# A change to a kernel

A Trainium2 kernel in raw Bass. Each change is traced through the code before it is run; then its result is given, and at the end why.

## The inputs

From the reference program:

~~~python
D_MODEL = 1024
BATCH = 1
SEQ = 256
DEPTH = 4
N_MIXERS = 3
N_LAYERS_A = (DEPTH + 2) // 3
N_LAYERS_B = (DEPTH + 1) // 3
N_LAYERS_C = DEPTH // 3
A_HEADS = 8
A_DK = 128
A_DV = 128
A_QK_W = A_HEADS * A_DK
A_V_W = A_HEADS * A_DV
A_CONV = 4
A_CHUNK = 64
A_IN_W = 2 * A_QK_W + 2 * A_V_W + 2 * A_HEADS
B_DH = 64
B_HEADS = D_MODEL // (2 * B_DH)
B_BLOCK = 128
REL_BUCKETS = 32
REL_MAX_DIST = 128
C_CHUNK = 128
C_HALF = 2 * D_MODEL
C_GROUPS = 8
C_GW = C_HALF // C_GROUPS
N_EXPERTS = 16
N_GROUPS = 4
EXPERTS_PER_GROUP = N_EXPERTS // N_GROUPS
TOP_K = 2
D_EXPERT = 512
DN_ALPHA = (2 * DEPTH) ** 0.25
DN_BETA = (8 * DEPTH) ** -0.25
EPS = 1e-5
kernel_name = "hybrid_deltanet_diffattn_gmlp_groupmoe"
_drawn_inputs = setup_inputs
def setup_inputs(seed: int = 0) -> dict:
    key = jax.random.key(seed)
    ks = iter(jax.random.split(key, 40))
    f32 = jnp.float32
    def nrm(shape, scale):
        return jax.random.normal(next(ks), shape, f32) * scale
    def gain(shape):
        return 1.0 + nrm(shape, 0.02)
    nA, nB, nC = N_LAYERS_A, N_LAYERS_B, N_LAYERS_C
    a_decay = jax.random.uniform(next(ks), (nA, A_HEADS), f32, 1.0, 16.0)
    dt = jnp.exp(jax.random.uniform(next(ks), (nA, A_HEADS), f32, math.log(1e-3), math.log(1e-1)))
    return {
        "x": nrm((BATCH, SEQ, D_MODEL), 1.0),
        "ln_mix_g": gain((DEPTH, D_MODEL)),
        "ln_mix_b": nrm((DEPTH, D_MODEL), 0.02),
        "ln_ffn_g": gain((DEPTH, D_MODEL)),
        "ln_ffn_b": nrm((DEPTH, D_MODEL), 0.02),
        "a_w_in": nrm((nA, D_MODEL, A_IN_W), D_MODEL ** -0.5),
        "a_conv": nrm((nA, A_CONV, 2 * A_QK_W + A_V_W), A_CONV ** -0.5),
        "a_a_log": jnp.log(a_decay),
        "a_dt_bias": dt + jnp.log(-jnp.expm1(-dt)),
        "a_norm_g": gain((nA, A_DV)),
        "a_w_out": nrm((nA, A_V_W, D_MODEL), A_V_W ** -0.5 * DN_BETA),
        "b_w_in": nrm((nB, D_MODEL, 3 * D_MODEL), D_MODEL ** -0.5),
        "b_lambda": nrm((nB, 4, B_DH), 0.1),
        "b_norm_g": gain((nB, 2 * B_DH)),
        "b_w_out": nrm((nB, D_MODEL, D_MODEL), D_MODEL ** -0.5 * DN_BETA),
        "rel_bias": nrm((REL_BUCKETS, B_HEADS), 0.2),
        "c_w_in": nrm((nC, D_MODEL, 2 * C_HALF), D_MODEL ** -0.5),
        "c_ln_g": gain((nC, C_HALF)),
        "c_ln_b": nrm((nC, C_HALF), 0.02),
        "c_w_s": nrm((nC, C_GROUPS, C_CHUNK, C_CHUNK), C_CHUNK ** -0.5),
        "c_b_s": gain((nC, C_GROUPS, C_CHUNK)),
        "c_w_out": nrm((nC, C_HALF, D_MODEL), C_HALF ** -0.5 * DN_BETA),
        "w_router": nrm((D_MODEL, N_EXPERTS), D_MODEL ** -0.5),
        "router_bias": nrm((N_EXPERTS,), 0.01),
        "e_w1": nrm((DEPTH, N_EXPERTS, D_MODEL, D_EXPERT), D_MODEL ** -0.5),
        "e_w3": nrm((DEPTH, N_EXPERTS, D_MODEL, D_EXPERT), D_MODEL ** -0.5),
        "e_w2": nrm((DEPTH, N_EXPERTS, D_EXPERT, D_MODEL), D_EXPERT ** -0.5 * DN_BETA),
    }
def setup_inputs(seed=0):
    import zlib
    import numpy as np
    out = dict(_drawn_inputs(seed))
    spreads = {}
    factors = {'a_norm_g': 2.977, 'b_norm_g': 3.091, 'c_ln_g': 21.365, 'c_ln_b': 46.419, 'c_b_s': 14.085}
    for name, (base, spread) in spreads.items():
        noise = np.random.default_rng([zlib.crc32(name.encode()), seed]).standard_normal(out[name].shape)
        drawn = base * np.exp(spread * noise) if base else spread * noise
        out[name] = __import__('jax').numpy.asarray(drawn.astype(out[name].dtype))
    for name, factor in factors.items():
        out[name] = (out[name] * factor).astype(out[name].dtype)
    return out
~~~

## The kernel

This version passes the check below. Parts that the changes do not touch are left out, as marked.

~~~python
import math
from contextlib import ExitStack
import concourse.bass as bass
from concourse import mybir
F32 = mybir.dt.float32
ACT = mybir.ActivationFunctionType
ALU = mybir.AluOpType
AX = mybir.AxisListType.X
P = 128
D = 1024
SEQ = 256
TT = SEQ // P
KC = D // P
# ... lines 14 to 16 left out
E = 16
# ... lines 18 to 47 left out
class Turns:
# ... lines 49 to 51 left out
    def take(self, bank, *key):
        self.at[key] = (bank, self.count[bank])
        self.count[bank] += 1
# ... lines 55 to 57 left out
def plan(kinds, with_moe, w):
# ... lines 59 to 62 left out
        for tt in range(TT):
# ... lines 64 to 73 left out
    for i, kind in enumerate(kinds):
# ... lines 75 to 136 left out
        else:
# ... lines 138 to 150 left out
            for nh in range(2):
                for tt in range(TT):
                    turns.take(4 + 2 * tt + nh, "y", i, tt, nh)
                for kh in range(2):
                    unit(wout[kh * 1024:(kh + 1) * 1024, nh * 512:(nh + 1) * 512].rearrange("(k p) n -> p k n", p=P),
# ... lines 156 to 175 left out
def place_units(units):
# ... lines 177 to 179 left out
    def put(key, src, slot, after):
        times[slot] += 2 if src is None and (key[2] < 4 or slot == HALVES) else 1
# ... lines 182 to 184 left out
    for src, last in units:
# ... lines 186 to 192 left out
        for slot, after in free + [(EARLY, None), (LATE, None)]:
            put((i,) + waiting.pop(0), None, slot, after)
        free = []
        for p in range(E // 2):
            for step, part in enumerate(((0, 1), (2, 3), None, (4,), (5,))):
                if part is None:
# ... lines 199 to 207 left out
def trunk(nc, w, out, kinds=ALL_KINDS, with_moe=True):
# ... lines 209 to 211 left out
    with ExitStack() as ctx:
        def sb(name, shape):
            return ctx.enter_context(nc.sbuf_tensor(name, shape, F32))
        def sem(name):
            return ctx.enter_context(nc.semaphore(name))
        ring = [sb(f"ring{s}", [P, 8, 512]) for s in range(SLOTS)]
        early_slot = sb("early_slot", [P, UNIT])
        H = sb("H", [P, TT, D])
# ... lines 220 to 259 left out
        mv = sb("mv", [P, TT, 2])
        rs = sb("rs", [P, 4, TT])
# ... lines 262 to 267 left out
        before = sb("before", [P, 2, 8 + E])
# ... lines 269 to 322 left out
        XH = view(0, TT, D)
# ... lines 324 to 336 left out
        m_h = bB[:, 0:512]
        xc = view(9728, KC, XC)
        xr = [y_] + [work[:, 9728 + 2 * XC + c * D:9728 + 2 * XC + (c + 1) * D] for c in range(3)]
        bank = [ctx.enter_context(nc.psum_tensor(f"bank{b}", [P, 512], F32)) for b in range(8)]
        filled = [sem(f"filled{b}") for b in range(8)]
        drained = [sem(f"drained{b}") for b in range(8)]
        slot_in = [sem(f"slot_in{s}") for s in range(SLOTS + 3)]
        params_in = sem("params_in")
        masks_in = sem("masks_in")
        ident_in = sem("ident_in")
        rows_for_cols = sem("rows_for_cols")
        x_ready = [sem(f"x_ready{tt}") for tt in range(TT)]
        first_in = [sem(f"first_in{c}") for c in range(4)]
        rows_in = sem("rows_in")
        rows_scaled = sem("rows_scaled")
        rel_out = sem("rel_out")
        toep_in = sem("toep_in")
        cpar_in = sem("cpar_in")
        consts_set = sem("consts_set")
        var_ready = sem("var_ready")
# ... lines 357 to 362 stand in the diff
        spots_ready = sem("spots_ready")
        rows_out = sem("rows_out")
        rows_back = sem("rows_back")
        selb_step = sem("selb_step")
        silu_h = sem("silu_h")
        x_scaled = sem("x_scaled")
        x_moved = sem("x_moved")
        baton = sem("baton")
        weights_read = sem("weights_read")
        tap_ready = sem("tap_ready")
        silu_qkv = sem("silu_qkv")
        squares = sem("squares")
        rnorm = sem("rnorm")
        qk_normed = sem("qk_normed")
        ab_exp = sem("ab_exp")
        ab_mid = sem("ab_mid")
        gcol_ready = sem("gcol_ready")
        gexp = sem("gexp")
        gate_ready = sem("gate_ready")
        egb_ready = sem("egb_ready")
# ... lines 383 to 420 left out
        def wait_data(eng, *key):
            b, n = at[key]
            eng.wait_ge(filled[b], n + 1)
            return bank[b]
        def wait_copy(eng, *key):
            b, n = at[key]
            eng.wait_ge(drained[b], n + 1)
        def reads(j, tt, c, hg):
            return 6 * j + 2 * (2 * tt + c - 1) + hg + 1
        def emptied(ins, *key):
            ins.then_inc(drained[at[key][0]], 1)
# ... lines 432 to 436 left out
        def _(sp):
            def load(s, src):
                sp.dma_start(ring[s][:, :, :], src).then_inc(slot_in[s], 16)
            def load_expert(s, i, p, q, skip=()):
                if q < 4:
                    e, m = p * 2 + q // 2, 4 * (q % 2)
                    flat_slot = [x[:, c * 2048:(c + 1) * 2048] for x in pieces[s] for c in range(2 // len(pieces[s]))]
                    parts = [(flat_slot[n], w[name][i, e].rearrange("(p m) n -> p m n", p=P)[:, m:m + 4, :]) for n, name in enumerate(("e_w1", "e_w3"))]
                else:
                    src = w["e_w2"][i, p * 2 + q % 2].rearrange("(p m) n -> p m n", p=P)
                    share = 4 // len(pieces[s])
                    parts = [(piece, src[:, c * share:(c + 1) * share, :]) for c, piece in enumerate(pieces[s])]
                for c, (piece, src) in enumerate(parts):
# ... lines 450 to 469 left out
            for tt in range(TT):
                sp.dma_start(H[:, tt, :], w["x"][0, tt * P:(tt + 1) * P, :]).then_inc(x_ready[tt], 16)
            brought = 0
            halves_key = {key[0]: key for key, src, slot, after in loads if slot == HALVES and after[0] == "gathered"}
            for key, src, slot, after in loads:
                if key == 1:
                    sp.wait_ge(rows_for_cols, N_ROWS)
                if after is not None and after[0] == "moe" and after[1] == brought:
# ... lines 478 to 481 left out
                if after is not None:
# ... lines 483 to 486 left out
                if src is None and slot == HALVES and after[0] == "gathered":
                    load_expert(slot, *key, (1,))
                elif src is None:
                    load_expert(slot, *key)
                    if slot == LATE and after is None:
# ... lines 492 to 500 left out
            for tt in range(TT):
                sp.wait_ge(h_ready, 2 * (2 * n_layers - (0 if with_moe else n_layers)) + tt + 1)
                sp.dma_start(out[0, tt * P:(tt + 1) * P, :], H[:, tt, :]).then_inc(out_done, 16)
# ... lines 504 to 509 left out
        last_phase = phases[-1][0]
# ... lines 511 to 513 left out
        def _(pool):
# ... lines 515 to 522 left out
            for tt in range(TT):
                pool.tensor_scalar(H[:, tt, :], H[:, tt, :], ALPHA, None, ALU.mult).then_inc(h_ready, 1)
            ph = 0
            def residual(phase, which, i):
                nonlocal ph
                ph += 1
                pool.wait_ge(rows_in, 32 * ph)
                if phase == last_phase:
                    return
                own.then(pool.tensor_scalar(gB[:, :], gB[:, :], ALPHA, None, ALU.mult))
                pool.tensor_scalar(bB[:, :], bB[:, :], ALPHA, None, ALU.mult).then_inc(rows_scaled, 1)
                if which and with_moe:
                    pool.wait_ge(spots_ready, i + 1)
                    for n in range(2):
                        for tt in range(TT):
                            pool.indirect_dma_start(choice_rows, bass.IndirectOffsetOnAxis(ap=spots[:, n * TT + tt:n * TT + tt + 1], axis=0),
                                                    XH[:, tt, :], None).then_inc(rows_out, 16)
                    return
                pool.wait_ge(rows_scaled, ph)
                own.wait()
                if not which:
# ... lines 544 to 550 stand in the diff
                                                    gB[:, :].rearrange("t (p k) -> t k p", k=KC), ALU.mult))
                    else:
                        own.then(pool.tensor_tensor(H[:, tt, :], H[:, tt, :], gB[:, :], ALU.mult))
                own.wait()
                for tt in range(TT):
                    pool.tensor_tensor(H[:, tt, :], H[:, tt, :], bB[:, :], ALU.add).then_inc(h_ready, 1)
            def delta(i, j):
                for n in range(8):
                    src = (qT if n < 4 else kT)[:, 2 * (n % 4):2 * (n % 4) + 2, :]
                    pool.wait_ge(silu_qkv, 18 * j + 2 * n + 2)
                    if n >= 2:
                        wait_data(pool, "ss", i, n - 2)
                    pool.tensor_tensor(sq[n % 2].rearrange("p (a b) -> p a b", a=2), src, src, ALU.mult).then_inc(squares, 1)
                for tt in range(TT):
                    for hg in range(2):
                        pool.wait_ge(egb_ready, 4 * j + 2 * tt + hg + 1)
                        wait_data(pool, "qk", i, tt)
                        sl = qT[:, 4 * hg:4 * hg + 4, tt * P:(tt + 1) * P]
                        pool.tensor_tensor(sl, sl, half(EGB, hg), ALU.mult).then_inc(qdec, 1)
                def gate_gain(tt, nh):
# ... lines 571 to 614 left out
        def _(act):
# ... lines 616 to 625 left out
            for dst, src in rows:
                act.dma_start(dst, src).then_inc(rows_for_cols, 16)
# ... lines 628 to 630 left out
                small.append((wab[:, j, :, :], w["a_w_in"][j][:, 4096:4112].rearrange("(k p) n -> p k n", p=P)))
                small.append((alog[:, j, :], bcast(w["a_a_log"][j], HEADS)))
                small.append((dtb[:, j, :], bcast(w["a_dt_bias"][j], HEADS)))
                small.append((angb[:, j, :], bcast(w["a_norm_g"][j], P)))
            small.append((lamb[:, :, :].rearrange("p a b -> p (a b)"), bcast(w["b_lambda"], 256)))
            small.append((bngb[:, :], bcast(w["b_norm_g"], P)))
            small.append((wr[:, :, 0:E], w["w_router"].rearrange("(p k) n -> p k n", p=P)))
            small.append((rbias[:, :], bcast(w["router_bias"], E)))
            assert 16 * (len(small) + 1) == N_PARAMS
            for dst, src in small:
                act.dma_start(dst, src).then_inc(params_in, 16)
            act.wait_ge(consts_set, 5)
            act.dma_start(rel33[0:REL_BUCKETS, :], w["rel_bias"]).then_inc(params_in, 16)
            def ht_chunks(phase):
                for k in range(0, KC, 2):
                    ps = wait_data(act, "ht", phase, k)
                    c = (0 if phase % 2 else 2) * 32 + (phase - 1) // 2 * 8 + k
                    emptied(a(HT[:, k, :], ps[:, 0:SEQ], ACT.Identity, scale=lncols[:, c:c + 1],
                              bias=lncols[:, c + 32:c + 33]), "ht", phase, k)
            ln_count = 0
# ... lines 651 to 657 stand in the diff
                    ts = slice(n, n + 1) if parts == TT else slice(0, TT)
# ... lines 659 to 664 stand in the diff
                a(ssq[:, 2, tt, :], ssq[:, 0, tt, :], ACT.Sqrt, bias=epsc[:, 0:1], scale=1.0 / P).then_inc(rms_ready, 1)
            def heads_out_T(i, tt, dst):
                ps = wait_data(act, "oT", i, tt, 0)
                emptied(a(dst(tt)[:, 0:4, :], wide(ps[:, :]), ACT.Copy), "oT", i, tt, 0)
            def delta(i, j, nn):
                def rates():
                    act.wait_ge(params_in, N_PARAMS)
                    emptied(a(abr[:, 0:2, :, :].rearrange("p k t h -> p t k h"),
                              wait_data(act, "ab", i)[:, 0:32].rearrange("p (t k h) -> p t k h", t=TT, k=2), ACT.Copy), "ab", i)
                    act.wait_ge(ab_mid, 2 * j + 1)
                    own.link(a(abr[:, 4, :, :], abr[:, 3, :, :], ACT.Exp, scale=-1.0))
                    own.then(a(abr[:, 5, :, :], abr[:, 1, :, :], ACT.Exp, scale=-1.0))
                    own.then(a(abr[:, 4, :, :], abr[:, 4, :, :], ACT.Ln, bias=1.0))
                    a(gsc[:, 7, 0, :], alog[:, j, :], ACT.Exp).then_inc(ab_exp, 1)
                def rel_rows():
                    emptied(a(relrow[:, :], wait_data(act, "relrow")[0:HEADS, 0:TOEP], ACT.Copy), "relrow")
                    wait_copy(act, "relrow")
                    act.dma_start(scratch, relrow[:, :]).then_inc(rel_out, 16)
                def silu(c):
                    wait_copy(act, "conv", i, c)
                    dst = (qT, kT)[c // 8][:, c % 8, :]
                    a(dst, cv[c % 4], ACT.Silu).then_inc(silu_qkv, 1)
                def tap(c):
                    ps = wait_data(act, "conv", i, c)
                    if c < 16:
                        if c >= 4:
                            act.wait_ge(silu_qkv, 18 * j + c - 3)
                        dst = cv[c % 4]
                    else:
                        dst = vT[:, c - 16, :]
                    a(dst, ps[:, 0:SEQ], ACT.Copy, scale=convcols[:, j, 72 + c:73 + c]).then_inc(tap_ready, 1)
# ... lines 696 to 703 left out
                for c in range(16, 24):
# ... lines 705 to 709 left out
                    emptied(a(lnr[n % 2], ps[:, :], ACT.Ln, bias=epsc[:, 1:2]), "ss", i, n)
                    wait_copy(act, "ss", i, n)
                    a(lnr[n % 2], lnr[n % 2], ACT.Exp, scale=-0.5).then_inc(rnorm, 1)
# ... lines 713 to 720 left out
                own.then(a(gsc[:, 4, :, :], gsc[:, 0, :, :], ACT.Exp))
                a(gsc[:, 5, :, :], gsc[:, 3, :, :], ACT.Exp).then_inc(gexp, 1)
                for tt in range(TT):
                    for hg in range(2):
# ... lines 725 to 727 left out
                        a(half(EGB, hg), wide(ps[:, :]), ACT.Exp).then_inc(egb_ready, 1)
                    for hg in range(2):
                        wait_copy(act, "GB", i, tt, hg)
                        for h in range(4 * hg, 4 * hg + 4):
                            ins = a(DT[tt][:, h, :], DT[tt][:, h, :], ACT.Exp, bias=gsc[:, 2, tt, h:h + 1])
                        ins.then_inc(decay, 1)
                    for hg in range(2):
                        for key, dst in (("Ktok", Ktok), ("Vtok", Vtok)):
                            ps = wait_data(act, key, i, tt, hg)
                            emptied(a(half(dst[tt], hg), wide(ps[:, :]), ACT.Copy), key, i, tt, hg)
# ... lines 738 to 740 left out
                def inverse(tt):
                    for lv in range(1, LEVELS):
# ... lines 743 to 749 left out
                        if lv < LEVELS - 1:
                            for h in (2 * lv - 2, 2 * lv - 1):
                                ins = a(kd[tt][:, h, :], Ktok[tt][:, h, :], ACT.Copy, scale=gsc[:, 5, tt, h:h + 1])
# ... lines 753 to 760 left out
                def state(tt):
                    for c in range(2):
# ... lines 763 to 765 left out
                        emptied(a(NW[c], chunked(ps[:, :]), ACT.Copy, scale=-1.0), "W", i, tt, c)
# ... lines 767 to 778 left out
                def scale_state(tt, c):
                    before = (0, 0) if c else (0, 1)
                    for hg in range(2):
                        act.wait_ge(state_read, reads(j, tt, c, hg))
                        wait_copy(act, "su", i, *before, hg)
                        for h in range(4 * hg, 4 * hg + 4):
                            ins = a(S[:, h, :], S[:, h, :], ACT.Copy, scale=egl[:, tt, h, c:c + 1])
# ... lines 786 to 791 left out
            def attention(i, j):
                if j == 0:
                    act.wait_ge(lam_dot, 1)
                    a(lm[:, 2:4], lm[:, 0:2], ACT.Exp).then_inc(lam_exp, 1)
                for c in range(16):
                    ps = wait_data(act, "qkT", i, c)
                    emptied(a((bq, bk)[c // 8][:, c % 8, :], ps[:, 0:SEQ], ACT.Copy, scale=0.125 if c < 8 else 1.0), "qkT", i, c)
                def v_in(tt, nh):
                    emptied(a(Vb[:, tt, nh * 512:(nh + 1) * 512], wait_data(act, "v", i, tt, nh)[:, :], ACT.Copy), "v", i, tt, nh)
                for h in range(HEADS + 2):
                    if h < HEADS:
                        act.wait_ge(nmax, HEADS * j + h + 1)
                        for m in range(2):
                            a(L[h % 2][:, m, 0:P], L[h % 2][:, m, 0:P], ACT.Exp, bias=sm[:, h, m:m + 1], accum_out=sm[:, h, 4 + m:5 + m])
                            ins = a(L[h % 2][:, m, P:TOEP], L[h % 2][:, m, P:TOEP], ACT.Exp, bias=sm[:, h, 2 + m:3 + m], accum_out=sm[:, h, 6 + m:7 + m])
# ... lines 807 to 817 left out
            def gmlp(i, j):
# ... lines 819 to 823 left out
                for u in (4, 5, 6, 7, 0, 1, 2, 3):
                    for tt in range(TT):
                        ps = wait_data(act, "z", i, u, tt)
                        dst = v_[:, tt, (u - 4) * 512:(u - 3) * 512] if u >= 4 else u_[:, tt, u * 512:(u + 1) * 512]
                        emptied(a(dst, ps[:, :], ACT.Gelu), "z", i, u, tt)
                    if u == 7:
                        ln_rstd()
                for g in range(0, 8, 2):
                    ps = wait_data(act, "uT", i, g)
                    emptied(a(uT[:, 2 * g:2 * g + 2, :], ps[:, :].rearrange("p (a b) -> p a b", a=2), ACT.Copy), "uT", i, g)
            def rows_load(phase, which, i):
                if phase == 1:
                    act.wait_ge(rel_out, 16)
                else:
                    act.wait_ge(h_ready, 2 * phase)
                if not which:
                    steps = act.snap(steps_done)
                    act.wait_ge(baton, steps)
                g, b = lnp[which]
                act.dma_start(gB[:, :], bcast(w[g][i], D)).then_inc(rows_in, 16)
                act.dma_start(bB[:, :], bcast(w[b][i], D)).then_inc(rows_in, 16)
            def toeplitz():
                act.wait_ge(rel_out, 16)
                act.dma_start(flip, w["consts"][:, C_FLIP:C_ALL]).then_inc(toep_in, 16)
                for lo, n, off in ((0, P, P), (P, SEQ, 0)):
# ... lines 849 to 855 stand in the diff
                first = at[("moe", i)]
                def pair(it, lead):
                    more = GATHER_STEPS if lead else 0
                    counted = [act.value_load(counts[0:1, bass.ds(it * 2 + j, 1)], min_val=0, max_val=SEQ) for j in range(2)]
                    def turned(j):
                        b = 2 + j
                        act.wait_ge(filled[b], it * 3 + (first[b] + 2))
                        a(hT[j], bank[b][:, SEQ:].rearrange("p (m c) -> p m c", m=4), ACT.Copy).then_inc(drained[b], 1)
                    for j in range(2):
                        b = 2 + j
                        if j and not lead:
                            turned(0)
                        act.wait_ge(filled[b], it * 3 + (first[b] + 1))
                        a(sil[j][CAP:, :], bank[b][0:CAP, :], ACT.Silu).then_inc(silu_h, 1)
                        with act.If(counted[j] > CAP):
                            with act.Fori(1, PASSES) as n:
                                with act.If(counted[j] > n * Q + Q):
                                    b0 = act.snap(steps_done)
                                    act.wait_ge(baton, b0 + (more + 2))
                                    a(m_sil[CAP:, 0:SEQ], bank[5][0:CAP, 0:SEQ], ACT.Silu).then_inc(baton, 1)
                                    act.wait_ge(baton, b0 + (more + 5))
                                    a(m_turned[:, 0:SEQ + P], bank[6][:, 0:SEQ + P], ACT.Copy).then_inc(baton, 1)
                                    act.wait_ge(baton, b0 + (more + 7))
                                    a(m_y, bank[7][:, :], ACT.Copy).then_inc(baton, 1)
                                    act.reg_add(steps_done, steps_done, PASS_STEPS + more)
                    for j in range(2):
                        if lead or j:
                            turned(j)
                        if lead and j == 0:
                            for k in range(1, KC, 2):
# ... lines 886 to 889 left out
                                emptied(a(xc[:, k, 0:2 * SEQ], ps[:, :], ACT.Identity, scale=lncols[:, c:c + 1], bias=lncols[:, c + 32:c + 33]), "cg", i, k)
                    for j in range(2):
                        b = 2 + j
                        act.wait_ge(filled[b], it * 3 + (first[b] + 3))
                        for nh in range(2):
                            ins = a(y_[CAP * j:CAP * (j + 1), nh * 512:(nh + 1) * 512], bank[b][nh * CAP:(nh + 1) * CAP, :], ACT.Copy)
                        ins.then_inc(drained[b], 1)
                pair(0, True)
                with act.Fori(1, E // 2) as it:
                    pair(it, False)
            steps_done = act.alloc_register("steps_done_act")
            act.reg_mov(steps_done, 1)
            wait_copy(act, "cols")
            nn = 0
            for i, kind in enumerate(kinds):
                j = kinds[:i].count(kind)
                if kind == 0:
                    delta(i, j, nn)
                    nn += 1
                elif kind == 1:
                    attention(i, j)
                    for tt in range(TT):
                        heads_root(nn, tt)
                        heads_out_T(i, tt, lambda n: bOT[:, :, n * P:(n + 1) * P])
                    nn += 1
# ... lines 915 to 927 stand in the diff
                    ht_chunks(2 * i + 2)
        @block.vector
        def _(dve):
            v = nc.vector
            own = Chain(dve, v_chain)
            def ht_chunks(phase):
                for k in range(0 if phase == 0 else 1, KC, 1 if phase == 0 else 2):
                    ps = wait_data(dve, "ht", phase, k)
                    if phase == 0:
                        emptied(v.tensor_copy(HT[:, k, :], ps[:, 0:SEQ]), "ht", phase, k)
                    else:
                        c = (0 if phase % 2 else 2) * 32 + (phase - 1) // 2 * 8 + k
                        emptied(v.tensor_scalar(HT[:, k, :], ps[:, 0:SEQ], lncols[:, c:c + 1], lncols[:, c + 32:c + 33],
                                                ALU.mult, ALU.add), "ht", phase, k)
            rsq = 0
            def block_stats(X, tt, b):
                own.then(v.bn_stats(stats[:, tt, 6 * b:6 * b + 6], X[:, tt, b * 512:(b + 1) * 512]))
            def aggregate(ts, blocks):
                nonlocal rsq
                own.wait()
                for tt in ts:
                    ins = v.bn_aggr(mv[:, tt, :], stats[:, tt, 0:6 * blocks])
                    if tt != ts[-1]:
                        own.then(ins)
                rsq += 1
                ins.then_inc(var_ready, 1)
            def root(ts):
                dve.wait_ge(rstd_ready, rsq)
                c = slice(ts[0], ts[-1] + 1)
                own.link(v.reciprocal(rs[:, 0, c], rs[:, 0, c]))
                own.link(v.scalar_tensor_tensor(rs[:, 1, c], mv[:, c, 1], EPS, rs[:, 0, c], ALU.add, ALU.mult))
                own.link(v.scalar_tensor_tensor(rs[:, 1, c], rs[:, 1, c], -0.5, rs[:, 0, c], ALU.mult, ALU.mult))
                own.link(v.scalar_tensor_tensor(rs[:, 3, c], rs[:, 1, c], 1.5, rs[:, 0, c], ALU.add, ALU.mult))
            def rstd(blocks):
# ... lines 962 to 968 stand in the diff
                        dst = XH[:, tt, kh * 512:(kh + 1) * 512].rearrange("t (k p) -> t k p", p=P)
                        src = H[:, tt, :].rearrange("t (p k) -> t k p", k=KC)[:, 4 * kh:4 * kh + 4, :]
                    elif tt:
                        src, ready = bank[6 + kh][:, :], drained[6 + kh]
                    v.tensor_scalar(dst, src, mv[:, tt, 0:1], rs[:, 3, tt:tt + 1], ALU.subtract, ALU.mult).then_inc(ready, 1)
            def layer_norm(phase):
                i = phase // 2 - 1
                first = at[("moe", i)]
                def bank_stats(tt, nh):
                    b = 4 + 2 * tt + nh
                    dve.wait_ge(filled[b], first[b] + E // 2)
                    if tt == 0:
                        dve.wait_ge(drained[b], first[b] + E // 2 - 1)
                        sl = H[:, 0, nh * 512:(nh + 1) * 512]
                        v.tensor_tensor(sl, bank[b][:, :], sl, ALU.add).then_inc(drained[b], 1)
                        dve.wait_ge(drained[b], first[b] + E // 2)
                        block_stats(H, 0, nh)
                    else:
                        own.then(v.bn_stats(stats[:, tt, 6 * nh:6 * nh + 6], bank[b][:, :]))
                bank_stats(0, 0)
# ... lines 989 to 994 left out
                if phase == last_phase:
                    dve.wait_ge(rows_in, 32 * len(phases))
                    for tt in range(TT):
                        if tt:
                            root((tt,))
                        for nh in range(2):
                            c = slice(nh * 512, (nh + 1) * 512)
                            src = bank[6 + nh][:, :] if tt else H[:, tt, c]
                            own.then(v.scalar_tensor_tensor(H[:, tt, c], src, mv[:, tt, 0:1], gB[:, c], ALU.subtract, ALU.mult))
                        own.wait()
                        v.scalar_tensor_tensor(H[:, tt, :], H[:, tt, :], rs[:, 3, tt:tt + 1], bB[:, :], ALU.mult, ALU.add).then_inc(h_ready, 1)
# ... lines 1006 to 1009 left out
            def add_mixed(i, out_T):
                for tt in range(TT):
                    for nh in range(2):
                        ps = wait_data(dve, "y", i, tt, nh)
                        sl = H[:, tt, nh * 512:(nh + 1) * 512]
                        emptied(v.tensor_tensor(sl, ps[:, :], sl, ALU.add), "y", i, tt, nh)
                        wait_copy(dve, "y", i, tt, nh)
                        block_stats(H, tt, nh)
                        if out_T is not None and (tt, nh) == (0, 0):
# ... lines 1019 to 1031 left out
            def heads_scale(nn, O_, scale, tt):
                dve.wait_ge(rms_ready, 2 * nn + tt + 1)
                own.link(v.reciprocal(ssq[:, 1, tt, :], ssq[:, 2, tt, :]))
                own.link(v.tensor_scalar(ssq[:, 3, tt, :], ssq[:, 1, tt, :], scale, None, ALU.mult))
                v.tensor_tensor(O_(tt), O_(tt), ssq[:, 3, tt, :].unsqueeze(2).to_broadcast([P, HEADS, P]), ALU.mult).then_inc(o_ready, 1)
            def heads_out_T(i, tt, dst):
                ps = wait_data(dve, "oT", i, tt, 1)
                emptied(v.tensor_copy(dst(tt)[:, 4:8, :], wide(ps[:, :])), "oT", i, tt, 1)
            def delta(i, j, nn):
# ... lines 1041 to 1052 left out
                def conv(c):
                    ps = wait_data(dve, "conv", i, c)
                    dve.wait_ge(tap_ready, 24 * j + c + 1)
                    dst = cv[c % 4] if c < 16 else vT[:, c - 16, :]
                    for back in (1, 2, 3):
                        col = 24 * (3 - back) + c
                        ins = v.scalar_tensor_tensor(dst[:, back:SEQ], ps[:, 0:SEQ - back], convcols[:, j, col:col + 1],
                                                     dst[:, back:SEQ], ALU.mult, ALU.add)
# ... lines 1061 to 1063 left out
                def normed(n):
                    dve.wait_ge(rnorm, 8 * j + n + 1)
                    dst = (qT if n < 4 else kT)[:, 2 * (n % 4):2 * (n % 4) + 2, :]
                    sc = float(P) ** -0.5 if n < 4 else 1.0
                    v.scalar_tensor_tensor(dst, dst, sc, lnr[n % 2].rearrange("p (a b) -> p a b", a=2), ALU.mult, ALU.mult).then_inc(qk_normed, 1)
# ... lines 1069 to 1140 left out
                def state(tt):
                    for c in range(2):
                        r = rows_of(c)
                        if (tt, c) != (0, 0):
                            for hg in range(2):
# ... lines 1146 to 1148 left out
                                ps = bank[at[("o", i, tt, c, hg)][0]]
# ... lines 1150 to 1210 left out
            def gmlp(i, j):
# ... lines 1212 to 1221 left out
                for tt in range(TT):
                    own.link(v.scalar_tensor_tensor(v_[:, tt, :], v_[:, tt, :], mv[:, tt, 0:1], gC, ALU.subtract, ALU.mult))
                    v.scalar_tensor_tensor(v_[:, tt, :], v_[:, tt, :], rs[:, 3, tt:tt + 1], bC, ALU.mult, ALU.add).then_inc(v_ln, 1)
# ... lines 1225 to 1235 left out
            def route(i):
# ... lines 1237 to 1262 left out
                own.link(v.tensor_reduce(rs[:, 1, :], V3(5), AX, ALU.add))
                own.link(v.reciprocal(rs[:, 2, :], rs[:, 1, :]))
                own.link(v.tensor_tensor(gates, V3(5), rs[:, 2, :].unsqueeze(2).to_broadcast([P, TT, E]), ALU.mult))
# ... lines 1266 to 1271 left out
            def experts(i, nres):
# ... lines 1273 to 1281 left out
                def part(b):
                    tt, nh = (b - 4) // 2, (b - 4) % 2
                    return H[:, tt, nh * 512:(nh + 1) * 512]
                def pair_x(g):
                    sl = x_[:, 4 * g:4 * g + 4, :]
                    v.tensor_tensor(sl, bank[g][:, :].rearrange("p (k c) -> p k c", k=4),
                                    lncols[:, g_col + 4 * g:g_col + 4 * g + 4].unsqueeze(2).to_broadcast([P, 4, 2 * CAP]), ALU.mult).then_inc(x_scaled, 1)
                def pair_x_shift(g):
                    sl = x_[:, 4 * g:4 * g + 4, :]
                    v.tensor_tensor(sl, sl, lncols[:, b_col + 4 * g:b_col + 4 * g + 4].unsqueeze(2).to_broadcast([P, 4, 2 * CAP]),
                                    ALU.add).then_inc(drained[g], 1)
# ... lines 1293 to 1300 left out
                for n in range(4):
                    src, dst = before[:, n % 2, :], before[:, 1 - n % 2, :]
                    own.link(v.tensor_tensor(dst[:, 8:], src[:, 8:], src[:, 8 - (1 << n):8 + E - (1 << n)], ALU.add))
# ... lines 1304 to 1325 left out
                def update_h():
                    dve.wait_ge(spread_set, i + 1)
                    dve.wait_ge(rows_scaled, 2 * i + 1)
                    for tt in range(TT):
                        own.then(v.tensor_tensor(H[:, tt, :].rearrange("t (p k) -> t k p", k=KC), XH[:, tt, :].rearrange("t (k p) -> t k p", k=KC),
                                                 gB[:, :].rearrange("t (p k) -> t k p", k=KC), ALU.mult))
                    own.wait()
                    for tt in range(TT):
                        v.tensor_tensor(H[:, tt, :], H[:, tt, :], bB[:, :], ALU.add).then_inc(h_ready, 1)
                def scattered(s):
                    for b in range(4, 8):
                        dve.wait_ge(drained[b], s + first[b])
                        dve.wait_ge(filled[b], s + (first[b] + 1))
                        v.tensor_tensor(part(b), bank[b][:, :], part(b), ALU.add).then_inc(drained[b], 1)
                def pair(it, lead):
# ... lines 1341 to 1370 left out
                    for j in range(2):
# ... lines 1372 to 1378 left out
                        v.tensor_tensor(by_m(h_[j]), bank[b][CAP:, :], sil[j][CAP:, :], ALU.mult).then_inc(drained[b], 1)
# ... lines 1380 to 1385 left out
                        with dve.If(counted[j] > CAP):
                            with dve.Fori(1, PASSES) as n:
                                with dve.If(counted[j] > n * Q + Q):
# ... lines 1389 to 1391 left out
                                    if lead:
                                        dve.wait_ge(baton, b0 + 2)
                                        v.tensor_tensor(m_x, bank[4][:, 0:SEQ].rearrange("p (k c) -> p k c", k=KC), columns(g_col, Q), ALU.mult).then_inc(baton, 1)
# ... lines 1395 to 1397 left out
                                    v.tensor_tensor(by_m(m_h[:, 0:SEQ]), bank[5][CAP:, 0:SEQ], m_sil[CAP:, 0:SEQ], ALU.mult).then_inc(baton, 1)
                                    dve.wait_ge(h_ready, 2 * nres)
                                    dve.wait_ge(baton, b0 + (more + 9))
                                    for b in range(4, 8):
                                        ins = v.tensor_tensor(part(b), bank[b][:, :], part(b), ALU.add)
# ... lines 1403 to 1438 left out
            for i, kind in enumerate(kinds):
# ... lines 1440 to 1463 left out
                if 2 * i + 1 != last_phase:
# ... lines 1465 to 1473 left out
        def _(pe):
            mm, tr = nc.tensor.matmul, nc.tensor.transpose
            unit_n = 0
            def fill(*key):
                b, n = at[key]
                if n:
                    pe.wait_ge(drained[b], n)
                return bank[b]
            def done(ins, *key):
                ins.then_inc(filled[at[key][0]], 1)
            def next_unit():
                nonlocal unit_n
                s, times = where[unit_n]
                if unit_n:
                    pe.wait_ge(slot_in[s], 16 * (times - (s == where[0][0])))
                unit_n += 1
                return ring[s]
            def ht_chunks(phase):
                if phase and phase % 2 == 0:
                    i = phase // 2 - 1
# ... lines 1494 to 1500 stand in the diff
                                pe.wait_ge(drained[b], at[("moe", i)][b] + E // 2)
                            ins = tr(bank[k][:, tt * P:(tt + 1) * P], H[:, tt, k * P:(k + 1) * P], ident)
                            if tt == TT - 1:
                                done(ins, "ht", phase, k)
                    return
                src = XH if phase % 2 else H
                pss = [fill("ht", phase, k) for k in range(KC)]
                for tt in range(TT):
                    if phase == 0:
# ... lines 1510 to 1516 stand in the diff
            def rows(dst, wt, n, phase=None):
                for k in range(KC):
                    if phase is not None:
                        wait_copy(pe, "ht", phase, k)
                    ins = mm(dst[:, 0:SEQ], wt[:, k, n * P:(n + 1) * P], HT[:, k, :], start=k == 0, stop=k == KC - 1)
                return ins
            def toks(dst, wt, tt, phase=None):
                for k in range(KC):
                    if phase is not None:
                        wait_copy(pe, "ht", phase, k)
                    ins = mm(dst[:, :], HT[:, k, tt * P:(tt + 1) * P], wt[:, k, :], start=k == 0, stop=k == KC - 1)
                return ins
            def turn_out(i, nn, tt, heads):
                pe.wait_ge(o_ready, 2 * nn + tt + 1)
                for g in range(2):
                    ps = fill("oT", i, tt, g)
                    for h in range(4 * g, 4 * g + 4):
                        ins = tr(ps[:, (h % 4) * P:(h % 4 + 1) * P], heads(h, tt), ident)
                    done(ins, "oT", i, tt, g)
            def heads_out(i, nn, heads, turned):
# ... lines 1537 to 1549 left out
            def delta(i, j, nn):
# ... lines 1551 to 1632 left out
                def state(tt):
# ... lines 1634 to 1679 left out
                    for hg in range(2):
# ... lines 1681 to 1683 left out
                        for h in range(4 * hg, 4 * hg + 4):
                            for c in range(2):
                                po = bank[at[("o", i, tt, c, hg)][0]]
# ... lines 1687 to 1790 left out
            def experts(i):
# ... lines 1792 to 1808 left out
                def gather(g):
                    for k in range(4):
                        for tt in range(TT):
                            ins = mm(bank[g][:, k * 2 * CAP:(k + 1) * 2 * CAP], XH[:, tt, (4 * g + k) * P:(4 * g + k + 1) * P], sel[:, tt, :],
# ... lines 1813 to 1815 left out
                def up(b, x, w1, w3, second_weights, later=None, then=None):
                    for k in range(KC):
                        if k == KC // 2:
                            second_weights()
                        if later is not None and k == then[0]:
                            later(*then[1:])
                        for lo, wt in ((0, w1), (CAP, w3)):
                            ins = mm(bank[b][lo:lo + CAP, :], x[:, k, :], wt[k], start=k == 0, stop=k == KC - 1, skip_group_check=True)
                            head = ins if k + lo == 0 else head
                    return head, ins
                def turn(b, h):
                    for m in range(4):
                        c = SEQ + m * CAP
                        ins = tr(bank[b][:, c:c + CAP], h[CAP:, m * P:(m + 1) * P], ident[CAP:, CAP:])
                        head = ins if m == 0 else head
                    return head, ins
                def narrow_up(b, x, w1, w3):
                    for k in range(KC):
                        for g in range(4):
                            ins = mm(bank[b][Q * g:Q * (g + 1), 0:SEQ], x[:, k, :], (w1, w3)[g // 2][k][:, g % 2 * SEQ:(g % 2 + 1) * SEQ],
                                     start=k == 0, stop=k == KC - 1, skip_group_check=True)
                    return ins
                def narrow_turn(b):
                    for tt in range(TT):
                        tr(bank[b][:, tt * P:(tt + 1) * P], m_selg[:, tt, :], ident)
                    for m in range(4):
                        for half in range(2):
                            ins = mm(bank[b][CAP * half:CAP * (half + 1), SEQ + Q * m:SEQ + Q * (m + 1)], m_h[CAP:, CAP * m:CAP * (m + 1)],
                                     ident[CAP:, CAP + Q * half:CAP + Q * (half + 1)], start=True, stop=True, skip_group_check=True)
                    return ins
                def narrow_down(b, w2):
                    h = m_turned[:, SEQ:SEQ + P].rearrange("p (m c) -> p m c", m=4)
                    for m in range(4):
                        for nh in range(2):
                            g = 2 * nh + m % 2
                            ins = mm(bank[b][Q * g:Q * (g + 1), :], h[:, m, :], w2[m][:, nh * 512:(nh + 1) * 512],
                                     start=m < 2, stop=m >= 2, skip_group_check=True)
                    return ins
                def down(b, h, w2, ms=range(4)):
                    for m in ms:
                        for nh in range(2):
                            ins = mm(bank[b][nh * CAP:(nh + 1) * CAP, :], h[:, m, :], w2[m][:, nh * 512:(nh + 1) * 512],
# ... lines 1858 to 1861 left out
                ready = (E // 2 + 1) * i
                pe.wait_ge(sel_ready, ready + 1)
# ... lines 1864 to 1867 left out
                def bring_h(tt):
                    for nh in range(2):
                        b = 4 + 2 * tt + nh
                        pe.wait_ge(drained[b], E // 2 - 1 + first[b])
                        mm(bank[b][:, :], ident, H[:, tt, nh * 512:(nh + 1) * 512], start=True, stop=False, skip_group_check=True)
                def scatter(s, last_wait=None, onto_h=()):
                    steps = pe.snap(steps_done)
                    pe.wait_ge(baton, steps)
                    pe.wait_ge(sel_ready, s + (ready + 2))
                    for b in (2, 3):
                        pe.wait_ge(drained[b], s * 3 + (first[b] + 3))
                    for tt in range(TT):
                        for nh in range(2):
                            b = 4 + 2 * tt + nh
                            pe.wait_ge(drained[b], s + first[b])
                            if b == 7 and last_wait is not None:
                                last_wait(3, 1)
                            mm(bank[b][:, :], selgT[:, tt * P:(tt + 1) * P], y_[:, nh * 512:(nh + 1) * 512], start=tt not in onto_h, stop=True,
# ... lines 1886 to 1895 left out
                def pair(it, lead):
                    more = GATHER_STEPS if lead else 0
                    counted = [pe.value_load(counts[0:1, bass.ds(it * 2 + j, 1)], min_val=0, max_val=SEQ) for j in range(2)]
                    def free(b, n):
                        pe.wait_ge(drained[b], it * PAIR_TURNS[b] + (first[b] + n))
                    def pass_free(b, j):
                        if j and not lead:
                            pe.wait_ge(drained[b], it + first[b])
                        elif lead:
                            pe.wait_ge(drained[b], at[("cg", i, b - 4)][1])
                        else:
                            pe.wait_ge(drained[b], it + (first[b] - 1))
                    def second_half():
                        wait_copy(pe, "first", i, 1)
# ... lines 1910 to 1919 left out
                    for j in range(2):
# ... lines 1921 to 1931 left out
                        elif lead:
                            head, tail = up(2 + j, x_[:, :, 0:CAP], w1, w3, second_weights, second_half, (KC // 2,))
# ... lines 1934 to 1938 left out
                        with pe.If(counted[j] > CAP):
                            with pe.Fori(1, PASSES) as n:
                                with pe.If(counted[j] > n * Q + Q):
# ... lines 1942 to 1945 left out
                                    if lead:
                                        for k in range(KC):
                                            for tt in range(TT):
                                                ins = mm(bank[4][:, k * Q:(k + 1) * Q], XH[:, tt, k * P:(k + 1) * P], m_sel[:, tt, :], start=tt == 0, stop=tt == TT - 1)
# ... lines 1950 to 1958 left out
                                    for tt in range(TT):
                                        for nh in range(2):
                                            rr = slice(nh * CAP, (nh + 1) * CAP)
                                            ins = mm(bank[4 + 2 * tt + nh][:, :], m_turned[rr, tt * P:(tt + 1) * P], m_y[rr, :], start=True, stop=True)
# ... lines 1963 to 2005 left out
            for i, kind in enumerate(kinds):
# ... lines 2007 to 2018 left out
                if 2 * i + 1 != last_phase:
# ... lines 2020 to 2072 left out
~~~

## The check

Each version is built for the chip and then run in the instruction-level simulator with its race detector on. The run must end, and the outputs must be finite and agree with the reference within bounds. A version can fail by a data race, a semaphore race, a deadlock, NaN or inf, wrong values, a read of memory that it has not written, or a refusal by the build. The simulator fills memory that was never written with NaN and refuses most reads of bytes that still belong to an earlier tile.

## Change 1, to the kernel above

~~~diff
--- before.py
+++ after.py
@@ -357,6 +357,8 @@
         rstd_ready = sem("rstd_ready")
         xhat_ready = sem("xhat_ready")
         h_ready = sem("h_ready")
+        shift_ready = sem("shift_ready")
+        xhat_last = sem("xhat_last")
         mask_ready = sem("mask_ready")
         sel_ready = sem("sel_ready")
         spread_set = sem("spread_set")
@@ -544,7 +546,8 @@
                     for k in range(KC):
                         wait_data(pool, "ht", phase, k)
                 else:
-                    pool.wait_ge(xhat_ready, 6 * i + 4)
+                    pool.wait_ge(xhat_ready, 5 * i + 3)
+                    pool.wait_ge(xhat_last, i + 1)
                 for tt in range(TT):
                     if which:
                         own.then(pool.tensor_tensor(H[:, tt, :].rearrange("t (p k) -> t k p", k=KC), XH[:, tt, :].rearrange("t (k p) -> t k p", k=KC),
@@ -651,7 +654,7 @@
             def ahead(func):
                 own.link(a(warm[:, :], epsc[:, 0:1], func))
             rsq = 0
-            def ln_rstd(parts=1):
+            def ln_rstd(parts=1, phase=None):
                 nonlocal rsq
                 ahead(ACT.Sqrt)
                 for n in range(parts):
@@ -659,6 +662,16 @@
                     rsq += 1
                     act.wait_ge(var_ready, rsq)
                     a(rs[:, 0, ts], mv[:, ts, 1], ACT.Sqrt, bias=epsc[:, 0:1]).then_inc(rstd_ready, 1)
+                    if phase is not None and n:
+                        second_half(phase)
+            def second_half(phase):
+                act.wait_ge(shift_ready, phase)
+                if phase % 2:
+                    dst = XH[:, 1, 512:].rearrange("t (k p) -> t k p", p=P)
+                    src, ready = H[:, 1, :].rearrange("t (p k) -> t k p", k=KC)[:, 4:, :], xhat_last
+                else:
+                    dst, src, ready = H[:, 1, 512:], bank[7][:, :], drained[7]
+                a(dst, src, ACT.Identity, scale=rs[:, 3, 1:2], bias=rs[:, 2, 1:2]).then_inc(ready, 1)
             def heads_root(nn, tt):
                 ahead(ACT.Sqrt)
                 act.wait_ge(ss_ready, 2 * nn + tt + 1)
@@ -849,7 +862,6 @@
                     act.dma_start(TBr.rearrange("p (h k) -> p h k", h=HEADS)[:, :, lo:lo + n],
                                   bass.AP(tensor=scratch.tensor, offset=off, ap=[[1, P], [TOEP, HEADS], [1, n]])).then_inc(toep_in, 16)
             def experts(i):
-                ahead(ACT.Exp)
                 emptied(a(logitT, wait_data(act, "rtq", i)[:, 0:SEQ], ACT.Copy), "rtq", i)
                 emptied(a(rt[:, 0, :], wait_data(act, "rt", i)[:, 0:TT * E], ACT.Exp, scale=-1.0), "rt", i)
                 wait_copy(act, "rank", i)
@@ -915,13 +927,14 @@
                 else:
                     gmlp(i, j)
                 rows_load(2 * i + 1, 1, i)
-                ln_rstd(TT)
+                ln_rstd(TT, 2 * i + 1)
+                ahead(ACT.Exp)
                 if 2 * i + 1 != last_phase:
                     ht_chunks(2 * i + 1)
                 if with_moe:
                     experts(i)
                     rows_load(2 * i + 2, 0, i)
-                    ln_rstd(TT)
+                    ln_rstd(TT, 2 * i + 2 if 2 * i + 2 != last_phase else None)
                 if 1 in kinds[i + 1:i + 2]:
                     toeplitz()
                 if i < n_layers - 1:
@@ -962,7 +975,9 @@
                 aggregate((0, 1), blocks)
                 root((0, 1))
             def normalise(phase, tt):
-                for kh in range(2):
+                if tt:
+                    v.scalar_tensor_tensor(rs[:, 2, 1:2], mv[:, 1, 0:1], -1.0, rs[:, 3, 1:2], ALU.mult, ALU.mult).then_inc(shift_ready, 1)
+                for kh in range(1 if tt else 2):
                     dst = src = H[:, tt, kh * 512:(kh + 1) * 512]
                     ready = xhat_ready
                     if phase % 2:
@@ -1494,7 +1509,7 @@
                     for tt, ks in ((0, range(6)), (1, range(6)), (0, (6, 7)), (1, (6, 7))):
                         for k in ks:
                             if tt == 0:
-                                pe.wait_ge(xhat_ready, 6 * i + 5 + k // 4)
+                                pe.wait_ge(xhat_ready, 5 * i + 4 + k // 4)
                                 fill("ht", phase, k)
                             elif k % 4 == 0:
                                 b = 6 + k // 4
@@ -1510,7 +1525,10 @@
                         pe.wait_ge(x_ready[tt], 16)
                     for k in range(KC):
                         if phase and k % 4 == 0:
-                            pe.wait_ge(xhat_ready, 6 * (phase // 2) + 2 * tt + k // 4 + 1)
+                            if (tt, k) == (1, 4):
+                                pe.wait_ge(xhat_last, phase // 2 + 1)
+                            else:
+                                pe.wait_ge(xhat_ready, 5 * (phase // 2) + 2 * tt + k // 4 + 1)
                         ins = tr(pss[k][:, tt * P:(tt + 1) * P], src[:, tt, k * P:(k + 1) * P], ident)
                         if tt == TT - 1:
                             done(ins, "ht", phase, k)
~~~

### Trace

1. The hunks, in order.
- New semaphores `shift_ready` and `xhat_last`.
- Pool `residual`: `xhat_ready` 6i+4 becomes 5i+3, plus `xhat_last` i+1.
- ACT `ln_rstd` gains `phase` and calls `second_half` after part n=1. New `second_half` reads H or bank 7 and `rs[:, 3, 1:2]`, `rs[:, 2, 1:2]`, writes XH or H for tt=1, columns 512 and up, and increments `xhat_last` or `drained[7]`.
- ACT `experts` loses `ahead(ACT.Exp)`. The layer loop gains it after the odd `ln_rstd`, and both calls there pass a phase, with None for the last one.
- DVE `normalise`: for tt=1 it writes `rs[:, 2, 1:2]`, increments `shift_ready`, and runs kh=0 only.
- PE `ht_chunks`: even phases wait on 5i+4+k//4. Odd phases wait on 5i+2tt+k//4+1, except (1,4), which waits on `xhat_last`.

2. The `xhat_ready` count. In an odd phase DVE makes two increments for tt=0 and one for tt=1, three in all. In an even phase tt=0 gives two, and tt=1 goes to `drained[6]`. That is five per layer.
For i=0, phase 1, PE waits 1, 2, 3 and then `xhat_last` 1. In phase 2, `5 * i + 4 + k // 4` gives 4 for k 0 to 3 and 5 for k 4 to 7, matching increments four and five.
For i=1, phase 3 has phase//2 = 1, so waits are 6, 7, 8, and `xhat_last` 2. Phase 4 waits are 9 and 10.
For i=3, phase 7, they are 16, 17, 18, and `xhat_last` 4. Phase 8 is the last phase and its branch in `layer_norm` uses `scalar_tensor_tensor` into H directly, without these counts. Every printed wait agrees.

3. The `shift_ready` count. DVE increments once for each phase whose tt=1 goes through `normalise`: phases 1 to 7. ACT waits `act.wait_ge(shift_ready, phase)`, values 1 to 7. Phase 8 passes None, so no eighth increment is awaited. One engine increments, one waits, values rise one by one.

4. Can ACT and DVE block each other? ACT in part n=1 waits `var_ready`, issues Sqrt with `.then_inc(rstd_ready, 1)`, then waits for the shift. DVE `root` needs `rstd_ready` at rsq, which ACT has already issued before it stops. If DVE aggregated both parts before its first root, both increments would still come before the ACT wait. The remaining needs of DVE before `normalise(phase, 1)` lie in lines 989 to 994, 1006 to 1009 and 1019 to 1031, which are left out. The printed parts need nothing that ACT issues after `second_half`.

5. Is `rs[:, 3, 1:2]` complete when the new DVE instruction reads it as a scalar-like input? The Trainium skill's page VectorE: DVE Perf Modes warns that the drain does not protect a same-engine read after write. The last line of `root` is wrapped in `own.link`. The body of `Chain` is unseen, but `heads_scale` reads `ssq[:, 3, tt, :]` directly after a link with no other wait, so a link must include the wait. `mv[:, 1, 0:1]` comes from `bn_aggr`, whose `var_ready` increment ACT awaited before raising `rstd_ready`, which `root` awaited. Both inputs are settled.

6. What about the ACT reads of `rs[:, 2, 1:2]` and `rs[:, 3, 1:2]`? The new instruction itself carries the increment, so its result has landed, and the linked root write precedes it. Both pointers are [P,1] in SBUF, legal for an activation.

7. Who overwrites row 2 next? `route` writes `v.reciprocal(rs[:, 2, :], rs[:, 1, :])`. The router logits reach DVE through PE, and PE passes (tt,k)=(1,4) only after `xhat_last`, set by completion of the ACT instruction. ACT also drains "rt" later in its own stream. The route entry waits are in omitted lines, but its Exp input `rt[:, 0, :]` is written by ACT after `second_half`. Route reads its gates before the even phase writes the shift. In the even direction, the next shift follows a root that waited an `rstd_ready` issued by ACT after the earlier `second_half`. Rows 0 and 1 are not read by `second_half`.

8. Odd-phase data. `XH[:, 1, 512:]` viewed as t k p has shape [P,4,128]. The source `H[:, 1, :]` split (p k) with k=8 and cut `[:, 4:, :]` is also [P,4,128], the same selection as kh=1 in `normalise`. All 128 partitions stay on dim 0.
The H columns were added by DVE in `add_mixed`, with `wait_copy` on "y" before the stats, so `shift_ready` covers them. XH is a view of the work area used by the mixer. DVE was already ordered behind those uses when it wrote this half, and ACT now starts from an increment made at that same point of the DVE stream. DVE writes XH tt=1 columns 0 to 511 meanwhile, which is disjoint.

9. Later readers of that XH half. PE transposes wait `xhat_last`, and its gather matmuls follow in the same stream. Pool scatters XH rows only after `spots_ready`, a product of routing. DVE `update_h` reads XH and rewrites H after `spread_set`, after routing too. The overwriting of H cannot pass the ACT read of H, because `xhat_last` rises on completion of that read and write. Without MoE, Pool waits both semaphores.

10. Even phase, PSUM. ACT reads `bank[7]` while DVE reads `bank[6]`. The Trainium skill's PSUM page makes a collision per bank and quadrant, so these are separate. Does anything still touch bank 7? DVE's `bn_stats` of bank 7 feeds the aggregate before `var_ready`, hence is complete. PE finished with `filled[7]`, awaited by `bank_stats`. The next PE write to bank 7, the k=7 transpose, comes after the (1, range(6)) trips, where k=4 waits `drained[7]` at first+8. The ACT increment supplies exactly that last unit.

11. Is `drained[7]` open to a semaphore race with two incrementers? The earlier units of the expert loop come from DVE scatter adds and precede `shift_ready`. The next unit comes from DVE emptying "ht" k=7, after `filled[7]`, after PE saw the ACT increment. The sequence is fully ordered. ACT empties even k only, so it never handles "ht" on bank 7.

12. Even phase, H. ACT writes `H[:, 1, 512:]`. PE `bring_h` read those bytes as a moving operand before its final fill, awaited by DVE. DVE tt=1 writes columns 0 to 511 only. PE transposes for k of 4 and more at tt=1 follow the k=4 wait. Pool's in-place multiply waits `filled` for all eight "ht" keys, so it follows those reads.

13. Arithmetic. The shift is mean × -1 × rstd, and Identity gives rstd·x - mean·rstd, equal to (x - mean)·rstd up to rounding. The stats row index 1 matches tt=1 in both scale and bias.

14. The moved `ahead(ACT.Exp)` writes only `warm` through a link, as before, and now precedes the Identity chunks. The Trainium skill's ScalarE page says that cheap functions are filler in every set, and a missing one gets its load from the back end. Two semaphores more leave no printed limit crossed. `second_half` in ACT and the one inside PE's `pair` are separate local names.

15. Weighing. No fault follows from the printed lines. The riskiest new access is the ACT read of bank 7 with its write into H. It is opened by `act.wait_ge(shift_ready, phase)` and closed towards PE by the `drained[b]` wait at `at[("moe", i)][b] + E // 2`. What remains is an unseen wait or work-area access in omitted lines. The forecast is a pass.

Verdict before the run: it passes the check (chance of passing: 90 in 100).

### Result

The version passed the check. It also gave the right result on a Trainium2 chip.

## Why change 1 passed

A near version failed with a semaphore race:

~~~text
SemaphoreRace: PE (I-9010) waits for semaphore $143 xhat_ready >= 3, which can be met by DVE (I-3579) (incremented it to 3) and also by Activation (I-1392) (incremented it to 4): on hardware the wait may pass after either.
~~~

From that version to this one:

~~~diff
--- before.py
+++ after.py
@@ -359,4 +359,5 @@
         h_ready = sem("h_ready")
         shift_ready = sem("shift_ready")
+        xhat_last = sem("xhat_last")
         mask_ready = sem("mask_ready")
         sel_ready = sem("sel_ready")
@@ -546,5 +547,6 @@
                         wait_data(pool, "ht", phase, k)
                 else:
-                    pool.wait_ge(xhat_ready, 6 * i + 4)
+                    pool.wait_ge(xhat_ready, 5 * i + 3)
+                    pool.wait_ge(xhat_last, i + 1)
                 for tt in range(TT):
                     if which:
@@ -667,5 +669,5 @@
                 if phase % 2:
                     dst = XH[:, 1, 512:].rearrange("t (k p) -> t k p", p=P)
-                    src, ready = H[:, 1, :].rearrange("t (p k) -> t k p", k=KC)[:, 4:, :], xhat_ready
+                    src, ready = H[:, 1, :].rearrange("t (p k) -> t k p", k=KC)[:, 4:, :], xhat_last
                 else:
                     dst, src, ready = H[:, 1, 512:], bank[7][:, :], drained[7]
@@ -1508,5 +1510,5 @@
                         for k in ks:
                             if tt == 0:
-                                pe.wait_ge(xhat_ready, 6 * i + 5 + k // 4)
+                                pe.wait_ge(xhat_ready, 5 * i + 4 + k // 4)
                                 fill("ht", phase, k)
                             elif k % 4 == 0:
@@ -1524,5 +1526,8 @@
                     for k in range(KC):
                         if phase and k % 4 == 0:
-                            pe.wait_ge(xhat_ready, 6 * (phase // 2) + 2 * tt + k // 4 + 1)
+                            if (tt, k) == (1, 4):
+                                pe.wait_ge(xhat_last, phase // 2 + 1)
+                            else:
+                                pe.wait_ge(xhat_ready, 5 * (phase // 2) + 2 * tt + k // 4 + 1)
                         ins = tr(pss[k][:, tt * P:(tt + 1) * P], src[:, tt, k * P:(k + 1) * P], ident)
                         if tt == TT - 1:
~~~

`normalise` for tt=1 first issues the shift with `.then_inc(shift_ready, 1)`, then DVE's kh=0 instruction. `second_half` on ACT waits only for the shift, so nothing orders its completion against DVE's. In an odd phase both are awaited by PE before different transposes.

This version gives each its own counter. DVE raises `xhat_ready` to 3 in phase 1, which the wait at (tt, k) = (1, 0) needs, and ACT raises `xhat_last` to 1, which (1, 4) needs. The deciding line is `src, ready = ... [:, 4:, :], xhat_last`, with the matching PE and Pool waits.

The near version put ACT's increment on `xhat_ready` too. Its message names PE waiting for 3, met by DVE raising it to 3 or Activation raising it to 4. If ACT finished first, the count 3 would be its own, and PE could transpose `XH[:, 1, 0:512]` before DVE wrote it. The rule behind the message: an increment that a wait does not count must be ordered after the wait or after the increments that the wait counts.

In an even phase `xhat_ready` is raised only by DVE's two tt=0 halves. The tt=1 halves use `drained[6]` (DVE) and `drained[7]` (ACT), one increment each, so no count is shared there.

The trace in hindsight. Step 2 carries the decision: three DVE increments in an odd phase, two in an even one, five per layer, and `xhat_last` for ACT's half. Recounted, waits 1, 2, 3, then 4, 5, and 16, 17, 18 for phase 7 all agree. It never says why the split is needed: DVE's kh=0 and ACT's half are unordered. Step 11 asks that question of `drained[7]`, and step 15 ranks bank 7 as riskiest, not this counter.

Step 5 infers the meaning of `own.link` without the body of `Chain`. Steps 4, 7, 8 and 9 lean partly on left-out waits or work-area uses. The passes in the simulator and on the chip show no failure from these in those runs.

To carry over. When part of one engine's work moves to another engine, check whether the two parts still raise one semaphore without an order between them, and whether a wait below the final count can then be met by the wrong one.
